# A change to a kernel

A Trainium2 kernel in raw Bass. Each change is traced through the code before it is run; then its result is given, and at the end why.

## The inputs

From the reference program:

~~~python
D_MODEL = 1024
BATCH = 1
SEQ = 256
DEPTH = 1
SB_HEADS = 8
SB_HEAD_DIM = 64
MLA_HEADS = 8
QK_NOPE_DIM = 64
QK_ROPE_DIM = 32
V_HEAD_DIM = 64
Q_LORA_RANK = 256
KV_LORA_RANK = 128
SB_WIDTH = SB_HEADS * SB_HEAD_DIM
MLA_WIDTH = MLA_HEADS * V_HEAD_DIM
D_MIX = SB_WIDTH + MLA_WIDTH
IN_COLS = 3 * SB_WIDTH + Q_LORA_RANK + KV_LORA_RANK + QK_ROPE_DIM
D_FF = 2816
CONV_WIDTH = 3
PLE_DIM = 256
Q_BLOCK = 128
ROPE_THETA = 10000.0
NORM_EPS = 1e-6
MAX_POS_OFFSET = 4096
CHUNK = 64
D_MIX_2 = D_MODEL
C_CONV = D_MIX_2 // 4
CONV_WIDTH_2 = 31
N_HEADS = 8
HEAD_DIM = 64
D_ATT = N_HEADS * HEAD_DIM
D_Q_LAT = 256
D_KV_LAT = 128
IDX_HEADS = 8
IDX_DIM = 64
TOPK_MAX = 256
C_POOL = D_MIX_2 // 4
POOL_WINDOWS = (2, 4, 8, 16)
POOL_GROUP = C_POOL // 4
N_GROUPS = 4
EXPERTS_PER_GROUP = 8
N_EXPERTS = N_GROUPS * EXPERTS_PER_GROUP
D_EXPERT = 512
MOE_BLOCK = 128
EPS = 1e-6
IN_SPLITS = (C_CONV, C_CONV, D_Q_LAT, D_KV_LAT, IDX_HEADS * IDX_DIM, IDX_DIM, IDX_HEADS, C_POOL)
def setup_inputs(seed=0):
    out = dict(first_inputs(seed))
    for name, value in second_inputs(seed + 1).items():
        if name != "x":
            out[name + "_2"] = value
    return out
def setup_inputs(seed=0):
    import zlib
    import numpy as np
    out = dict(_drawn_inputs(seed))
    spreads = {}
    factors = {'conv_b': 6.183,
     'g_ple_gate': 5.526,
     'b_ple_gate': 8.0,
     'norm1_g_2': 8.0,
     'conv_b_2': 52.749,
     'conv_ln_g_2': 8.0,
     'conv_ln_b_2': 50.986,
     'q_norm_g_2': 8.0,
     'kv_norm_g_2': 8.0,
     'w_uq_2': 3.159,
     'w_uk_2': 3.061,
     'pool_scale_2': 5.623,
     'norm2_g_2': 5.33,
     'router_g_b_2': 8.0,
     'router_e_b_2': 8.0}
    for name, (base, spread) in spreads.items():
        noise = np.random.default_rng([zlib.crc32(name.encode()), seed]).standard_normal(out[name].shape)
        drawn = base * np.exp(spread * noise) if base else spread * noise
        out[name] = __import__('jax').numpy.asarray(drawn.astype(out[name].dtype))
    for name, factor in factors.items():
        out[name] = (out[name] * factor).astype(out[name].dtype)
    return out
~~~

## The kernel

This version passes the check below. Parts that the changes do not touch are left out, as marked.

~~~python
import math
import concourse.bass as bass
from concourse import mybir
from contextlib import ExitStack
import numpy as np
F32 = mybir.dt.float32
F32R = mybir.dt.float32r
I32 = mybir.dt.int32
ALU = mybir.AluOpType
ACT = mybir.ActivationFunctionType
AX = mybir.AxisListType
S = 256
NE = 32
RING = 7
SLOT = 4096
EPS = 1e-6
BIG = 1e30
GONE = -3.4e38
OUTSIDE = -3.0e38
COLS = [
    ("g_pre_mix", 8), ("g_q_lat", 2), ("g_kv_lat", 1), ("g_grp", 8), ("g_post_mix", 8), ("g_pre_ffn", 8),
    ("conv_w", 132), ("conv_b", 44), ("g_post_ffn", 8), ("g_ple_gate", 8), ("b_ple_gate", 8), ("g_post_ple", 8),
# ... lines 23 to 25 left out
COL = {}
NCOLS = 0
# ... lines 28 to 30 left out
CONSTS = [("ident", 128), ("ntri", 128), ("ones", 128), ("rcount", 512), ("freq", 1), ("sign", 1), ("rev", 16), ("iota", 32)]
CON = {}
NCON = 0
# ... lines 34 to 36 left out
STREAMS = ["win", "wqkv", "wo", "wup", "wdown", "wple", "wgate", "modw", "win2", "wsm2", "wout2", "exps"]
class Queue:
    def __init__(self, sem, serial=False):
        self.sem, self.count, self.items, self.serial = sem, 0, [], serial
    def __call__(self, fn, *waits, inc=1):
        if self.serial and self.count:
            waits += ((self.sem, self.count),)
        waits = tuple(list(w) if isinstance(w, list) else w for w in waits)
        self.items.append((waits, fn, self.sem if inc else None, 1))
        self.count += 1 if inc else 0
        return (self.sem, self.count)
    def dma(self, fn, sem, value, *waits):
        self.items.append((waits, fn, sem, 16))
        return (sem, value)
    def emit(self, eng):
        seen = {}
        def wait(w):
            if w is None:
                return
            if isinstance(w, list):
                for x in w:
                    wait(x)
                return
            sem, v = w
            if v > seen.get(id(sem), 0):
                eng.wait_ge(sem, v)
                seen[id(sem)] = v
        for waits, fn, sem, by in self.items:
# ... lines 65 to 69 left out
def build(nc, A, out):
    with ExitStack() as ctx:
        def sb(name, shape, dt=F32):
            return ctx.enter_context(nc.sbuf_tensor(name, shape, dt))
        def sem(name):
            return ctx.enter_context(nc.semaphore(name))
        ring = sb("ring", [128, RING * SLOT])
        xT = sb("xT", [128, 2048])
        with nc.sbuf_tensor("fr_h", [128, 2048], F32R) as fr_h:
            pass
        hT = sb("hT", [128, 2048])
        sq = sb("sq", [128, 2048])
        yT = sb("yT", [128, 2048])
        with nc.sbuf_tensor("fr", [128, 17408], F32R) as fr:
# ... lines 84 to 91 left out
        ps = ctx.enter_context(nc.psum_tensor("ps", [128, 8, 512], F32))
# ... lines 93 to 96 left out
        s_out = sem("s_out")
        def load(name, dst, src, *waits):
            return sp.dma(lambda e: e.dma_start(dst, src), sem(f"s_{name}"), 16, *waits)
        def col(name, k=0, n=1):
            o = COL[name][0] + k
            return cols[:, o:o + n]
        def cn(name):
            o, n = CON[name]
            return con[:, o:o + n]
        def tile(buf, k, o=0):
            return buf[:, o + k * S:o + (k + 1) * S]
        def bank(b, lo=0, hi=512):
            return ps[:, b, lo:hi]
        uses = [0] * RING
        freed = [None] * RING
        turn = [0]
        class Slot:
            def __init__(self, src, n, extra=None):
                if extra is not None:
                    name, places, waits = extra
                    self.i, self.parts, s_, lo = None, [], sem(f"s_{name}"), 0
                    for c, dst in enumerate(places):
# ... lines 119 to 130 left out
            def ap(self, lo, n):
                if self.i is None:
                    for a, b, m in self.parts:
                        if a <= lo and lo + n <= b:
                            return m[:, lo - a:lo - a + n]
                return self.mem[:, lo:lo + n]
            def free(self, token):
                if self.i is not None:
                    freed[self.i] = token
        def stream(name, j, n=SLOT, extra=None):
            return Slot(A[name][j][:, 0:n], n, extra)
        read = [None] * 8
        nextb = [0]
        def take():
            b = nextb[0] % 8
            nextb[0] += 1
            return b
        def mm(o, l, r, start, stop, *waits, inc=0):
            return pe(lambda e: e.matmul(o, l, r, start=start, stop=stop, skip_group_check=True), *waits, inc=inc)
        def chain(o, pairs, *waits, first=True):
            n = len(pairs)
            for k, p in enumerate(pairs):
                t = mm(o, p[0], p[1], first and k == 0, k == n - 1, list(waits) if k == 0 else None,
                       p[2] if len(p) > 2 else None, inc=int(k == n - 1))
            return t
        def a_copy(o, i, *w, scale=1.0):
            return act(lambda e: e.activation(o, i, ACT.Copy, scale=scale), *w)
        def a_fn(o, i, f, *w, **kw):
            return act(lambda e: e.activation(o, i, f, **kw), *w)
        def v_copy(o, i, *w):
            return dve(lambda e: e.tensor_copy(o, i), *w)
        def v_tt(o, a, b, op, *w):
            return dve(lambda e: e.tensor_tensor(o, a, b, op), *w)
        def v_ts(o, a, s1, s2, op0, op1, *w):
            if op1 is None:
                return dve(lambda e: e.tensor_scalar(o, a, s1, None, op0), *w)
            return dve(lambda e: e.tensor_scalar(o, a, s1, s2, op0, op1), *w)
        def v_stt(o, a, s, b, op0, op1, *w):
            return dve(lambda e: e.scalar_tensor_tensor(out=o, in0=a, scalar=s, in1=b, op0=op0, op1=op1), *w)
        def p_tt(o, a, b, op, *w):
            return pool(lambda e: e.tensor_tensor(o, a, b, op), *w)
        d_g = load("g", cols[:, 0:8], A["cols"][:, 0:8])
        d_x, d_w0 = [], []
        def first_piece(i):
            return load(f"w0{i}", ring[:, 1024 * i:1024 * i + 1024], A["win"][0][:, 1024 * i:1024 * i + 1024])
        for i in range(2):
            d_x.append(load(f"x{i}", xT[:, 1024 * i:1024 * i + 1024], A["xT"][:, 1024 * i:1024 * i + 1024]))
            d_w0 += [first_piece(2 * i), first_piece(2 * i + 1)]
        turn[0] = 1
        d_cols = load("cols", cols[:, 8:NCOLS], A["cols"][:, 8:NCOLS])
# ... lines 181 to 185 left out
        t_eps = dve(lambda e: e.memset(misc[:, 0:1], EPS))
        def norm_scale(src, nt, dim, which, *waits, at=0, b=None):
            t = a_fn(sq[:, at:at + nt * S], src, ACT.Square, *waits)
            b = take() if b is None else b
            t = chain(bank(b, 0, S), [(ones, tile(sq, k, at)) for k in range(nt)], t, read[b], d_con)
            r = rb[:, which, :]
            t = a_fn(sd[:, which, :], bank(b, 0, S), ACT.Sqrt, t, t_eps, bias=eps, scale=1.0 / dim)
            read[b] = t
            return r, dve(lambda e: e.reciprocal(r, sd[:, which, :]), t)
        def group_sums(b, squares, which):
            nt = len(squares)
            for k, (x, tok) in enumerate(squares):
                q = 32 * (k % 4)
                t = mm(ps[q:q + 32, b, 0:S], ones[:, 0:32], x, k < 4, k >= nt - 4, tok, read[b] if k < 4 else None, d_con,
                       inc=int(k == nt - 1))
            return a_copy(sd[:, which, :], bank(b, 0, S), t)
        def wide_factor(b, squares, which, dim, r):
            t = group_sums(b, squares, which)
            t = mm(bank(b, S, 512), ones, sd[:, which, :], True, True, t, inc=1)
            read[b] = t = a_fn(sd[:, which, :], bank(b, S, 512), ACT.Sqrt, t, t_eps, bias=eps, scale=1.0 / (32 * dim))
            return dve(lambda e: e.reciprocal(r, sd[:, which, :]), t)
        def token_sums(b, squares, which):
            t = group_sums(b, squares, which)
            for j in range(2):
                t2 = mm(ps[:, b, S + j:S + j + 1], sd[:, which, 128 * j:128 * j + 128], ones[:, 0:1], True, True, t, inc=j)
            return t2
        def apply_norm(dst, src, gain, nt, r, t_r, *waits, at=0):
            out_t = []
            for k in range(nt):
                out_t.append(v_stt(tile(dst, k, at), tile(src, k), gain(k), r, ALU.mult, ALU.mult, t_r, d_cols, *waits))
            return out_t
        qT, kT, vS = 0, 1024, 2048
# ... lines 218 to 220 left out
        cond, modp, pA, rxo = 15104, 6144, 16384, 17152
        oT = hT
        def wide(ap, n):
            return ap.rearrange("p (o t) -> p o t", o=1).broadcast_to([128, n, ap.shape[1]])
        def by(ap, n):
            return ap.rearrange("p (n t) -> p n t", t=n)
        silu_c = misc[:, 8:16]
        t_cond = []
        def spread_cond(*waits):
            c = ar[:, cond:cond + 256]
            t = pool(lambda e: e.memset(c, 0.0), *waits)
            t_cond.append(pool(lambda e: e.tensor_copy(by(c, 32)[:, :, 0], silu_c), t, t_silu))
        cm = yT[:, 1536:1920]
        t = pool(lambda e: e.memset(cm, 0.0))
        cmv = by(cm, 128)[:, 0:3:2, :]
        t_cm = pool(lambda e: e.affine_select(out=cmv, in_=cmv, pattern=[[0, 2], [-1, 128]], base=0,
                    channel_multiplier=1, compare_op=ALU.is_ge, fill=OUTSIDE), t)
        th = []
        for k in range(8):
            th.append(v_ts(tile(hT, k), tile(xT, k), col("g_pre_mix", k), None, ALU.mult, None, d_x[k // 4], d_g))
        tsq = [a_fn(sq[:, 1024 * i:1024 * i + 1024], xT[:, 1024 * i:1024 * i + 1024], ACT.Square, d_x[i]) for i in range(2)]
        t_silu = a_fn(silu_c, col("c", 0, 8), ACT.Silu, d_cols)
        def tiles_of(w, m, nt=8, ncol=512, width=128, src=None, toks=None, at=0):
            src, toks = (hT, th) if src is None else (src, toks)
            return [(w.ap(k * ncol + m, width), tile(src, k, at), toks[k]) for k in range(nt)]
        R, R2, RS = slice(64, 96), slice(64, 128), slice(96, 128)
        pf, kk, an = ar[R2, rt:rt + S], ar[R2, rt + S:rt + 2 * S], ar[R2, rt + 2 * S:rt + 3 * S]
        t = v_copy(pf, pos_i[R2, :], d_pos)
        t = v_ts(pf, pf, con[R2, CON["freq"][0]:CON["freq"][0] + 1], None, ALU.mult, None, t, d_con)
        t_ang = t
        C1, C2 = 6.28125, float(np.float32(round((2 * math.pi - 6.28125) * 2 ** 21) / 2 ** 21))
        C3 = 2 * math.pi - C1 - C2
        MAGIC = 12582912.0
        t_tab, t_an = [], None
        for name, add, dst in (("sin", 0.0, sinT), ("cos", 0.25, cosT)):
            o = ar[R2, dst:dst + S]
            t = v_ts(kk, pf, 1.0 / (2 * math.pi), add, ALU.mult, ALU.add, t, t_ang)
            t = v_ts(kk, kk, MAGIC, MAGIC, ALU.add, ALU.subtract, t)
            t = v_stt(o, kk, -C1, pf, ALU.mult, ALU.add, t)
            t = v_stt(o, kk, -C2, o, ALU.mult, ALU.add, t)
            t = v_stt(o, kk, -C3, o, ALU.mult, ALU.add, t)
            t = v_ts(o, o, add * 2 * math.pi, 3.1415925, ALU.add, ALU.min, t)
            t = v_ts(o, o, -3.1415925, None, ALU.max, None, t)
            t_tab.append(t)
        rx0 = ar[:, rxo:rxo + S]
        b = 0
        def x_stats():
            return wide_factor(0, [(tile(sq, k), tsq[k // 4]) for k in range(8)], 0, 1024, rx0)
        for k in range(8):
            for m in range(4):
                t = mm(bank(4 + m // 2, (m % 2) * S, (m % 2) * S + S), ring[:, 512 * k + 128 * m:512 * k + 128 * m + 128], tile(hT, k),
                       k == 0 and m % 2 == 0, k == 7, d_w0[k // 2], th[k], inc=int(m == 3))
        freed[0] = t1 = t2 = t
        t_rx = x_stats()
        t_q = []
        for j, t in enumerate((t1, t2)):
            o = ar[:, qT + 512 * j:qT + 512 * j + 512]
            read[4 + j] = v_stt(by(o, S), by(bank(4 + j), S), 0.125, wide(rx0, 2), ALU.mult, ALU.mult, t, t_rx)
            t_q.append(read[4 + j])
        for i, dst in enumerate((sinT, cosT)):
            o = ar[R2, dst:dst + S]
            t_tab[i] = a_fn(o, o, ACT.Sin, t_tab[i])
        o = ar[R2, sinT:sinT + S]
        t_tab[0] = v_ts(o, o, con[R2, CON["sign"][0]:CON["sign"][0] + 1], None, ALU.mult, None, t_tab[0])
        spread_cond()
        def soft_tables():
            act(lambda e: e.preload_act_table_set("natural_log_exp_and_others"), inc=0)
        soft_tables()
        w = stream("win", 1)
        t_k = []
        for j in range(2):
            b = 6 + j
            chain(bank(b, 0, S), tiles_of(w, 256 * j), w.ready)
            t = chain(bank(b, S, 512), tiles_of(w, 256 * j + 128))
            o = ar[:, kT + 512 * j:kT + 512 * (j + 1)]
            read[b] = v_tt(by(o, S), by(bank(b), S), wide(rx0, 2), ALU.mult, t, t_rx)
            t_k.append(read[b])
        w.free(t)
        rcol = misc[:, 4:6]
        for j in range(2):
            t = mm(ps[:, 1, j:j + 1], rx0[:, 128 * j:128 * j + 128], ones[:, 0:1], True, True, t_rx, inc=j)
        read[1] = t_rc = v_ts(rcol, ps[:, 1, 0:2], 1.0 / 128, None, ALU.mult, None, t)
        def pair(buf, i, n=768):
            return ar[:, buf + (i % 2) * 768:buf + (i % 2) * 768 + n]
        def strict(ap, *w):
            v = ap.rearrange("p (h n) -> p h n", n=384)
            ts = []
            for h in range(2):
                x = v[:, h, :].rearrange("p (c t) -> p c t", t=128)[:, 0:3:2, :]
                ts.append(pool(lambda e, x=x: e.affine_select(out=x, in_=x, pattern=[[0, 2], [1, 128]], base=-1,
                               channel_multiplier=-1, compare_op=ALU.is_ge, fill=0.0), *w))
            return ts
        OB = (6, 7)
        def weighted(i, src, v, t_src, t_vv, obank):
            for par in range(2):
                h = 2 * i + par
                o = ps[64 * par:64 * par + 64, obank, (i % 2) * S:(i % 2) * S + S]
                mm(o, ar[:, v + 64 * h:v + 64 * h + 64], src[:, par * 384:par * 384 + 256], True, False,
                   t_src, t_vv, read[obank] if i % 2 == 0 else None)
                t = mm(o[:, 128:256], ar[:, v + 512 + 64 * h:v + 512 + 64 * h + 64], src[:, par * 384 + 256:par * 384 + 384],
                       False, True, inc=1)
            return t
        def two(b):
            return ps[:, b:b + 2, 0:384]
        def as2(ap):
            return ap.rearrange("p (h n) -> p h n", n=384)
        z_done, c_done, w_done, pv_done, t_sps = {}, {}, {}, {}, {}
        nones = misc[:, 128:256]
        t_no = dve(lambda e: e.memset(misc[:, 128:256], -1.0))
        def sb_scores(i):
            b = 2 * (i % 2)
            for par in range(2):
                rows = slice(64 * par, 64 * par + 64)
                k0, q0 = kT + S * i, qT + S * i
                mm(ps[:, b + par, 0:256], ar[rows, k0:k0 + 128], ar[rows, q0:q0 + S], True, True,
                   read[b], read[b + 1], t_q, t_k)
                t = mm(ps[:, b + par, 256:384], ar[rows, k0 + 128:k0 + 256], ar[rows, q0 + 128:q0 + S],
                       False, True, inc=1)
            a, l = pair(sA, i), pair(sB, i)
            t_a = a_fn(as2(a), two(b), ACT.Abs, t, z_done.get(i - 2))
            t_a = a_fn(a, a, ACT.Exp, t_a, scale=-1.0)
            t_a = a_fn(l, a, ACT.Ln, t_a, c_done.get(i - 2), bias=1.0)
            z_done[i] = t_a
            t_s = v_stt(as2(l), two(b), 0.0, as2(l), ALU.max, ALU.add, t_a)
            t_sps[i] = [strict(l, t_s), t_no, d_con]
        def sb_weights(i):
            b = 2 * (i % 2)
            l = pair(sB, i)
            for par in range(2):
                o = ps[:, b + par, :]
                x = l[:, par * 384:par * 384 + 384]
                mm(o[:, 0:256], ntri, x[:, 0:256], False, False, t_sps[i])
                mm(o[:, 256:384], ntri, x[:, 256:384], False, False)
                t = mm(o[:, 128:256], nones, x[:, 256:384], False, True, inc=1)
            c_done[i] = t
            wt = pair(wT, i)
# ... lines 357 to 359 left out
        def sb_values(i):
            pv_done[i] = weighted(i, pair(wT, i), vS, w_done[i], t_v, OB[i // 2])
        mod = misc[:, 256:304]
        t_mod, part_of = [], {}
        def mod_slot(j):
            w = stream("modw", j)
            s_, b = j // 4, 4
            for kk_ in range(2):
                k = 2 * (j % 4) + kk_
                for q in range(4):
                    t = mm(ps[32 * q:32 * q + 32, b, :], ar[:, cond + 32 * k:cond + 32 * k + 32], w.ap(2048 * kk_ + 512 * q, 512),
                           k == 0, k == 7, w.ready, t_cond[-1], read[b] if k == 0 else None, inc=int(kk_ == 1 and q == 3))
            w.free(t)
            if j % 4 == 3:
                read[b] = part_of[s_] = v_copy(ar[:, modp:modp + 512], bank(b), t, part_of.get(s_ - 1))
        def mod_total(s_):
            b = 5
            for c in range(4):
                t = mm(ps[:, b, 4 * c:4 * c + 4], ar[:, modp + 128 * c:modp + 128 * c + 128], ident[:, 0:128:32], True, True,
                       part_of[s_], read[b], inc=int(c == 3))
            part_of[s_] = t
            turned_ = ps[:, b, 0:16].rearrange("p (c q) -> p q c", q=4)
            o, mb = (x.rearrange("p (q c) -> p q c", c=4) for x in (mod[:, 16 * s_:16 * s_ + 16], col("mod_b", 16 * s_, 16)))
            read[b] = t = v_tt(o, turned_, mb, ALU.add, t, d_cols)
            t_mod.append(t)
# ... lines 385 to 387 left out
        bq, bk, bkr = 4, 5, 6
        chain(bank(bq, 0, S), tiles_of(w, 0, ncol=448), w.ready, read[bq])
        t1 = chain(bank(bq, S, 512), tiles_of(w, 128, ncol=448))
        chain(bank(bk, 0, S), tiles_of(w, 256, ncol=448), read[bk])
        t2 = chain(ps[R2, bkr, 0:S], tiles_of(w, 384, ncol=448, width=64), read[bkr])
        w.free(t2)
        lat = yT
        read[bq] = t1 = v_tt(by(lat[:, 0:512], S), by(bank(bq), S), wide(rx0, 2), ALU.mult, t1, t_rx)
# ... lines 396 to 410 left out
        for j in range(2):
            b = 7 - j
            t = chain(bank(b), [(hT[:, k * S + 128 * j:k * S + 128 * (j + 1)], w.ap(k * 512, 512), th[k]) for k in range(8)],
                      w.ready, read[b])
            read[b] = a_copy(ar[:, vS + 512 * j:vS + 512 * (j + 1)], bank(b), t, t_rc, scale=rcol[:, j:j + 1])
            t_v.append(read[b])
        w.free(t)
        r, t_r = norm_scale(lat[:, 0:512], 2, 256, 0, t1, b=4)
        r2, t_r2 = norm_scale(lat[:, 512:768], 1, 128, 1, tk, b=5, at=1024)
# ... lines 420 to 427 left out
        KVU = 2048
        t_qm, t_km, t_osb = [], [], []
        t_x2 = None
        for i in range(4):
            b = 4 + i % 2
            for par in range(2):
                h = 2 * i + par
                t = chain(bank(b, par * S, par * S + S),
                          [(w.ap(k * 1024 + 128 * h, 128), tile(ar, k, qn), t_qn[k]) for k in range(2)], w.ready, read[b])
            q2 = ar[:, qm + 512 * i:qm + 512 * i + 512]
            tq1 = a_copy(q2[0:64, :], ps[0:64, b, :], t)
            x1 = q2[R, :].rearrange("p (h t) -> p h t", t=S)
            o = rt + 2 * S
# ... lines 441 to 448 left out
            if i == 0:
                read[OB[0]] = a_copy(oT[:, 0:512], bank(OB[0]), pv_done[1])
                t_osb.append(a_fn(ar[:, 0:512], oT[:, 0:512], ACT.Square, read[OB[0]]))
            if i == 1:
                sb_weights(2)
                sb_weights(3)
        for i in range(4):
            b = 4 + i % 2
            t = chain(bank(b, 0, S), [(w.ap(KVU + 128 * i, 128), ar[:, kvn:kvn + S], t_kvn)], read[b])
            for par in range(2):
                o = ar[0:64, km + 512 * i + S * par:km + 512 * i + S * par + S]
                read[b] = a_copy(o, ps[64 * par:64 * par + 64, b, 0:S], t)
            t_km.append(read[b])
        t_vm = []
        for j in range(2):
            b = 4 + j
            t = chain(bank(b), [(ar[:, kvn + 128 * j:kvn + 128 * j + 128], w.ap(KVU + 512, 512))], read[b])
            read[b] = v_copy(ar[:, vm + 512 * j:vm + 512 * j + 512], bank(b), t)
            t_vm.append(read[b])
        w.free(t)
        sb_values(2)
        sb_values(3)
        read[OB[1]] = a_copy(oT[:, 512:1024], bank(OB[1]), pv_done[3])
        t_osb.append(a_fn(ar[:, 512:1024], oT[:, 512:1024], ACT.Square, read[OB[1]]))
        def softmax_heads(score_pair, mask_pair, scale, v, t_vv, bufs, small, fill=None):
# ... lines 474 to 476 left out
            def part1(i):
# ... lines 478 to 487 left out
                for par in range(2):
                    for lo, hi, c in ((0, 128, par), (128, 384, 2 + par)):
                        x = s[:, par * 384 + lo:par * 384 + hi]
                        te.append(a_fn(x, x, ACT.Exp, t3, bias=m[:, 4 + c:5 + c], scale=scale,
                                       accum_out=m[:, 8 + c:9 + c]))
                t4 = dve(lambda e: e.reciprocal(m[:, 12:16], m[:, 8:12]), te)
                tn = []
                for par in range(2):
                    for lo, hi, c in ((0, 128, par), (128, 384, 2 + par)):
                        x = s[:, par * 384 + lo:par * 384 + hi]
                        tn.append(v_ts(x, x, m[:, 12 + c:13 + c], None, ALU.mult, None, t4))
                ptok[i] = tn
            def part2(i):
                b = 2 * (i % 2)
                s = sbuf[i % 2]
                for par in range(2):
                    for n, lo in ((0, 0), (1, 128), (2, 256)):
                        x = s[:, par * 384 + lo:par * 384 + lo + 128]
                        o = ps[:, b + par, n * 128:n * 128 + 128]
                        t = pe(lambda e, x=x, o=o: e.transpose(o, x, ident), ptok[i], read[b], read[b + 1],
                               inc=int(par == 1 and n == 2))
                turned[i] = t
                p = pbuf[i % 2]
                read[b] = read[b + 1] = a_copy(as2(p), two(b), t, done.get(i - 2))
                turned[10 + i] = read[b]
            def part3(i):
                done[i] = weighted(i, pbuf[i % 2], v, turned[10 + i], t_vv, OB[i // 2])
            for step, i in ((1, 0), (1, 1), (0, 0), (2, 0), (0, 1), (1, 2), (3, 0), (0, 2), (2, 1), (0, 3), (1, 3), (3, 1),
                            (0, 4), (2, 2), (0, 5), (3, 2), (2, 3), (0, 6), (3, 3)):
                if step:
                    (part1, part2, part3)[step - 1](i)
                elif fill:
                    fill(i)
                if (step, i) == (3, 1):
                    yield done[1]
            yield done[3]
        def mla_scores(i, b):
            for par in range(2):
                h = 2 * i + par
                q, k = qm + S * h, km + S * h
                mm(ps[:, b + par, 0:128], ar[0:96, q:q + 128], ar[0:96, k:k + 128], True, True,
                   t_qm, t_km, t_kmr, read[b], read[b + 1])
                t = mm(ps[:, b + par, 128:384], ar[0:96, q + 128:q + 256], ar[0:96, k:k + 256], True, True, inc=1)
            t_mla[0] = t
            return t
        t_mla = [None]
        def mla_mask(i, b, s, t, t_free):
            t = v_tt(as2(s), two(b), wide(cm, 2), ALU.add, t, t_free, t_cm)
            read[b] = read[b + 1] = t
            return t
        small = misc[:, 16:48]
        tg = []
        def sb_group():
            r = rb[:, 0, :]
            t_r = wide_factor(5, [(tile(ar, k), t_osb[k // 2]) for k in range(4)], 0, 512, r)
            tg.extend(apply_norm(hT, hT, lambda k: col("g_grp", k), 4, r, t_r))
        OX, OW = (0, 2048), [4096, 5120] + [7680 + 1024 * k for k in range(6)]
        o_n, o_free, wo, th, w_o = [0], [None] * 8, {}, [None] * 8, []
        def split(src, hi, lo, low, *waits):
            t = a_copy(hi, src, *waits)
            return low(lo, src, hi.bitcast(F32), ALU.subtract, t)
        def out_low(k, t, low, *waits):
            hi, lo = (tile(fr, k, o) for o in OX)
            th[k] = split(tile(hT, k), hi, lo, low, t, t_osb, *waits)
        def out_parts(n, k, low, *waits):
            i = o_n[0] % 8
            o_n[0] += 1
            h, l = fr[:, OW[i]:OW[i] + 512], fr[:, OW[i] + 512:OW[i] + 1024]
            wo[n, k] = i, h, l, split(w_o[n].ap(512 * k, 512), h, l, low, w_o[n].ready, o_free[i], *waits)
        def mla_fill(i):
            if i == 0:
                mod_slot(0)
                mod_slot(1)
            elif i < 4:
                mod_slot(1 + i)
            elif i == 4:
                mod_total(0)
                sb_group()
            else:
                mod_slot(i)
            if i == 6:
                w_o.extend([stream("wo", j) for j in range(2)])
                for k in range(4):
                    out_low(k, tg[k], v_tt, t_mla[0])
                    out_parts(0, k, v_tt if k % 2 else p_tt, t_mla[0])
        t_om = []
        for j, t in enumerate(softmax_heads(mla_scores, mla_mask, 96 ** -0.5, vm, t_vm,
                              ((yT[:, 0:768], yT[:, 768:1536]), (ar[:, pA:pA + 768], sq[:, 1280:2048])), small, mla_fill)):
            o = oT[:, 1024 + 512 * j:1536 + 512 * j]
            read[OB[j]] = a_copy(o, bank(OB[j]), t)
            t_om.append(a_fn(sq[:, 512 * j:512 * j + 512], o, ACT.Square, read[OB[j]]))
        def row_scale(b, nt, at, dim, c, *waits):
            for j in range(2):
                for k in range(nt):
                    o = at + k * S + 128 * j
                    t = mm(ps[:, b, j:j + 1], sq[:, o:o + 128], ones[:, 0:1], j == 0 and k == 0, k == nt - 1, *waits,
                           inc=int(j == 1 and k == nt - 1))
            return row_root(b, dim, c, t)
        def row_root(b, dim, c, t, at=0):
            m = misc[:, c:c + 4]
            read[b] = t = a_fn(m[:, 0:2], ps[:, b, at:at + 2], ACT.Sqrt, t, t_eps, bias=eps, scale=1.0 / dim)
            return m[:, 2:4], dve(lambda e: e.reciprocal(m[:, 2:4], m[:, 0:2]), t)
        def over_rows(b, r, *waits):
            for j in range(2):
                t = mm(bank(b, 128 * j, 128 * j + 128), r[:, j:j + 1].broadcast_to([128, 128]), ident, True, True, *waits, inc=j)
            return t
        part, fac, mt, dg = misc[:, 56:60], misc[:, 72:78], yT, rb[:, 0, :]
        def token_square(j, n, src, *waits):
            i = 2 * j + n
            return a_fn(sq[:, 512 * i:512 * i + 512], src, ACT.Square, *waits, accum_out=part[:, i:i + 1])
        def token_diagonal(j, *waits, beside=None):
            t = v_tt(fac[:, j:j + 1], part[:, 2 * j:2 * j + 1], part[:, 2 * j + 1:2 * j + 2], ALU.add, *waits)
            if beside:
                beside()
            t = a_fn(fac[:, 2 + j:3 + j], fac[:, j:j + 1], ACT.Sqrt, t, t_eps, bias=eps, scale=1.0 / 1024)
            t = dve(lambda e: e.reciprocal(fac[:, 4 + j:5 + j], fac[:, 2 + j:3 + j]), t)
            return v_ts(dg[:, 128 * j:128 * j + 128], ident, fac[:, 4 + j:5 + j], None, ALU.mult, None, t, d_con)
        def leave(j, n, b, t, t_sq, t_mt, t_dg, *waits):
            i = 2 * j + n
            t_sq[j, n] = token_square(j, n, bank(b), t)
            def copy():
                read[b] = t_mt[j, n] = v_copy(mt[:, 512 * i:512 * i + 512], bank(b), t_sq[j, n], *waits)
            if n:
                t_dg[j] = token_diagonal(j, t_sq[j, 0], t_sq[j, 1], beside=copy)
            else:
                copy()
        def to_features(j, TB, *waits):
            out = []
            for k in range(8):
                b = TB[k // 2]
                o = (k % 2) * S + 128 * j
                t = mm(bank(b, o, o + 128), mt[:, 1024 * j + 128 * k:1024 * j + 128 * k + 128], dg[:, 128 * j:128 * j + 128], True, True,
                       read[b] if j == 0 else None, *waits, inc=k % 2)
                out += [t] if k % 2 else []
            return out
        def add_turned(TB, gain, tt):
            out = []
            for k in range(8):
                b, x = TB[k // 2], tile(xT, k)
                t = v_stt(x, bank(b, (k % 2) * S, (k % 2) * S + S), gain(k), x, ALU.mult, ALU.add, tt[0][k // 2], tt[1][k // 2], d_cols)
                read[b] = t
                out.append(t)
            return out
        def x_square(i, tx_):
            return a_fn(sq[:, i * 512:(i + 1) * 512], xT[:, i * 512:(i + 1) * 512], ACT.Square, tx_[2 * i + 1])
        def wo_part(j, n, ks):
            for k in ks:
                i, wh, wl, t_w = wo[n, k]
                xh, xl = (fr[:, o + S * k + 128 * j:o + S * k + 128 * j + 128] for o in OX)
                o = bank(2 * j + n)
                mm(o, xh, wh, k == 0, False, t_w, th[k], read[2 * j + n])
                mm(o, xl, wh, False, False)
                t = o_free[i] = mm(o, xh, wl, False, k == 7, inc=1)
            return t
        for k in range(2):
# ... lines 643 to 645 left out
        for n in range(2):
            for j in range(2):
                wo_part(j, n, range(4))
                if (j, n) == (0, 0):
                    r = rb[:, 1, :]
                    t_r = wide_factor(5, [(tile(sq, k), t_om[k // 2]) for k in range(4)], 1, 512, r)
                    for k in range(4, 8):
                        tg.append(v_stt(tile(hT, k), tile(hT, k), col("g_grp", k), r, ALU.mult, ALU.mult, t_r, t_om))
                        out_low(k, tg[k], v_tt)
            for k in range(4, 8):
                out_parts(n, k, p_tt if n and k % 2 else v_tt)
            w_o[n].free([wo[n, k][3] for k in range(8)])
        XH, XL, FH, FL, WP = 0, 2048, 4096, 9728, 15360
        wp_n, wp_free, t_oT = [0], [None] * 4, []
        def weight_parts(src, low, *waits):
            i = wp_n[0] % 4
            wp_n[0] += 1
            buf, o = (fr, WP + 1024 * i) if i < 2 else (fr_h, 1024 * (i - 2))
            h, l = buf[:, o:o + 512], buf[:, o + 512:o + 1024]
            return i, h, l, split(src, h, l, low, wp_free[i], t_oT if i >= 2 else None, *waits)
        w_up = stream("wup", 0)
        ahead = [weight_parts(w_up.ap(512 * k, 512), p_tt, w_up.ready, t_om) for k in range(2)]
        t_sq, t_mt, t_dg = {}, {}, {}
        for n in range(2):
# ... lines 670 to 672 left out
        t_oT.append(t)
        ahead += [weight_parts(w_up.ap(512 * k, 512), p_tt, w_up.ready) for k in range(2, 4)]
        TB = (6, 7, 0, 1)
        tt = [to_features(j, TB, t_dg[j], t_mt[j, 0], t_mt[j, 1]) for j in range(2)]
# ... lines 677 to 692 left out
        FB = (0, 1, 4, 5)
# ... lines 694 to 743 left out
        DB = {(0, 0): 2, (0, 1): 3, (1, 0): 6, (1, 1): 7}
# ... lines 745 to 748 left out
        def down_parts(f, n):
            return weight_parts(w_d[f // 4].ap((f % 4) * 1024 + 512 * n, 512), v_tt, w_d[f // 4].ready)
        def down(f, j, n, wh, wl, t_w):
            fh, fl = (fr[:, o + S * f + 128 * j:o + S * f + 128 * j + 128] for o in (FH, FL))
            o = bank(DB[j, n])
            mm(o, fh, wh, f == 0, False, t_w, t_f[f], read[DB[j, n]])
            mm(o, fh, wl, False, False)
            return mm(o, fl, wh, False, f == 21, inc=1)
# ... lines 757 to 779 left out
        def embed(j, n):
            b = 5 + j
            t = chain(bank(b), [(ar[:, pT + k * S + 128 * j:pT + k * S + 128 * j + 128], w_p.ap(k * 1024 + 512 * n, 512))
                                for k in range(2)], w_p.ready, d_p, read[b])
            o = eT + 1024 * j + 512 * n
            read[b] = t_e[j, n] = a_copy(ar[:, o:o + 512], bank(b), t)
            return t
        GX, GW = (4096, 6144), [8192 + 1024 * k for k in range(6)] + [WP, WP + 1024]
        w_g = [stream("wgate", n) for n in range(2)]
        g_free, wg = {}, {}
        def gate_parts(n, k):
            h, l = fr[:, GW[k]:GW[k] + 512], fr[:, GW[k] + 512:GW[k] + 1024]
            wg[n, k] = h, l, split(w_g[n].ap(512 * k, 512), h, l, p_tt if n == 0 or k % 2 else v_tt, w_g[n].ready, t_down, g_free.get(k))
        embed(0, 0)
        TB = (0, 1, 2, 3)
# ... lines 795 to 797 left out
        t_x, th = [], []
        def gate_low(k):
            hi, lo = (tile(fr, k, o) for o in GX)
            t = a_fn(hi, tile(xT, k), ACT.Copy, t_x[k], t_down, scale=col("g_ple_gate", k))
            th.append(v_stt(lo, tile(xT, k), col("g_ple_gate", k), hi.bitcast(F32), ALU.mult, ALU.subtract, t))
# ... lines 803 to 822 left out
        ZB = {(0, 0): 6, (1, 0): 7, (0, 1): 0, (1, 1): 1}
        t_gz, t_sq, t_dg = {}, {}, {}
        def gate(j, n, k):
            wh, wl, t_w = wg[n, k]
            xh, xl = (fr[:, o + S * k + 128 * j:o + S * k + 128 * j + 128] for o in GX)
            o = bank(ZB[j, n])
            mm(o, xh, wh, k == 0, False, t_w, th[k], read[ZB[j, n]])
            mm(o, xl, wh, False, False)
            t_gz[j, n] = g_free[k] = mm(o, xh, wl, False, k == 7, inc=1)
# ... lines 832 to 856 left out
        TB = (2, 3, 6, 7)
# ... lines 858 to 864 left out
        def modulated(part_scale, part_shift, gain):
            gc = misc[:, 64:72]
            t_g = v_stt(gc, mod[:, 8 * part_scale:8 * part_scale + 8], 1.0, col(gain, 0, 8), ALU.add, ALU.mult, t_mod)
            o = []
            for k in range(8):
                t = v_stt(tile(hT, k), tile(xT, k), gc[:, k:k + 1], bank(3, 0, S), ALU.mult, ALU.mult, t_over, t_g, t_gz[1, 1])
                o.append(a_fn(tile(hT, k), tile(hT, k), ACT.Identity, t, bias=mod[:, 8 * part_shift + k:8 * part_shift + k + 1]))
            read[3] = t
            return o
# ... lines 874 to 882 left out
        th = modulated(1, 0, "norm1_g")
# ... lines 884 to 901 left out
        t_cp = {}
        def taps(lo, hi):
            for k in range(lo, hi):
                o = ar[:, wT + S * (k % 6):wT + S * (k % 6) + S]
                t = a_fn(o, upad[:, 1, k:k + S], ACT.Copy, t_cp.get(k - 6), scale=col("conv_k2", 31 + k))
                t_c[1] = t_cp[k] = p_tt(acc[1], acc[1], o, ALU.add, t, t_c[1])
# ... lines 908 to 961 left out
        def top_rounds(n):
            for _ in range(n):
                for c, (lo, hi) in enumerate(((0, 128), (128, 384))):
                    x, m = wk[:, lo:hi], m8[:, 8 * c:8 * c + 8]
                    tw[c] = dve(lambda e, x=x, m=m: e.max(m, x), tw[c])
                for c, (lo, hi) in enumerate(((0, 128), (128, 384))):
                    x, m = wk[:, lo:hi], m8[:, 8 * c:8 * c + 8]
                    tw[c] = dve(lambda e, x=x, m=m: e.match_replace(x, m, x, GONE), tw[c])
# ... lines 970 to 1004 left out
        UQ, UK, UV, RW = 0, 1024, 2048, 2560
# ... lines 1006 to 1038 left out
        def pview(o, c):
            return ar[:, o:o + 272 * c].rearrange("p (c t) -> p c t", t=272)
# ... lines 1041 to 1047 left out
        for lo, src, c in ((0, p2, 0), (64, p4, 0), (0, p8, 1), (64, p16, 1)):
# ... lines 1049 to 1062 left out
        def dsa_scores(i, b):
            for par in range(2):
                q = qabs + S * (2 * i + par)
                mm(ps[:, b + par, 0:128], ar[:, q:q + 128], ar[:, ckvn:ckvn + 128], True, True,
                   t_qa[i], t_ckv, read[b], read[b + 1])
                t = mm(ps[:, b + par, 128:384], ar[:, q + 128:q + 256], ar[:, ckvn:ckvn + 256], True, True, inc=1)
            return t
        def dsa_mask(i, b, s, t, t_free):
            m2 = ma.rearrange("p (o n) -> p o n", o=1).broadcast_to([128, 2, 384])
            t = v_tt(as2(s), two(b), m2, ALU.add, t, t_free, t_ma)
            read[b] = read[b + 1] = t
            return t
        w_2 = [stream("wout2", j) for j in range(2)]
        mixed, started = [None] * 8, set()
        def wout2(i, ks, last=False):
            b = 4 + i
            for n in range(2):
                for k in ks:
                    t = mm(bank(b, n * S, n * S + S), w_2[i // 2].ap(k * 512 + 256 * (i % 2) + 128 * n, 128), tile(yT, k),
                           b not in started, last and k == ks[-1], w_2[i // 2].ready, mixed[k], read[b],
                           inc=int(n == 1 and k == ks[-1]))
                    started.add(b)
            return t
# ... lines 1086 to 1105 left out
        OB = (6, 7)
# ... lines 1107 to 1113 left out
        LG, ST = 0, 1
        tt, t_lg, t_sq = [], None, {}
        act(lambda e: e.preload_act_table_set("sqrt_and_others"), inc=0)
        def tile_logits(k):
            for j in range(2):
                o = k * S + 128 * j
                t = mm(ps[:, LG, 36 * j:36 * j + 36], xT[:, o:o + 128], rwg[:, 36 * k:36 * k + 36], k == 0 and j == 0, k == 7,
                       tt[k], t_rwg, read[LG], inc=j)
            return t
        t_sums = {}
        def tile_squares(k):
            q = 32 * (k % 4)
            t_sums[k] = mm(ps[q:q + 32, ST, 0:S], ones[:, 0:32], tile(sq, k % 4), k < 4, k >= 4, t_sq[k], read[ST], inc=1)
            return t_sums[k]
        place = {k: (4 + k // 2, S * (k % 2)) for k in range(4)}
        place.update({4: (6, 0), 5: (2, 0), 6: (7, 0), 7: (3, 0)})
        def wout2_tile(k, ks):
            b, o = place[k]
            for kk_ in ks:
                t = mm(bank(b, o, o + S), w_2[k // 4].ap(kk_ * 512 + 256 * (k // 2 % 2) + 128 * (k % 2), 128), tile(yT, kk_),
                       b not in started, kk_ == ks[-1], w_2[k // 4].ready, mixed[kk_], read[b], inc=int(kk_ == ks[-1]))
                started.add(b)
            return t
        def residual(k, t):
            b, o = place[k]
            x = tile(xT, k)
            read[b] = t = v_stt(x, bank(b, o, o + S), mod[:, 16 + k:17 + k], x, ALU.mult, ALU.add, t, t_mod)
            tt.append(t)
            t_sq[k] = a_fn(tile(sq, k % 4), x, ACT.Square, t, t_rc, t_sums.get(k - 4))
# ... lines 1143 to 1169 left out
        TOKB = (2, 3, 4, 5)
        def token_major(n):
            b = TOKB[n]
            for c in range(4):
                k = 4 * (n % 2) + c
                x = xT[:, k * S + 128 * (n // 2):k * S + 128 * (n // 2) + 128]
                t = pe(lambda e, b=b, c=c, x=x: e.transpose(ps[:, b, 128 * c:128 * c + 128], x, ident), read[b], tt[k],
                       inc=int(c == 3))
            return t
# ... lines 1179 to 1188 left out
        YB = (4, 5, 6, 7)
        def over_tokens(i):
            for c in range(4):
                k = 4 * (i % 2) + c
                mm(bank(YB[i], 128 * c, 128 * c + 128), xT[:, k * S + 128 * (i // 2):k * S + 128 * (i // 2) + 128], ident,
                   c == 0, False, tt[k], read[YB[i]])
# ... lines 1195 to 1198 left out
        def alloc(n):
            nonlocal go
            o = ar[:, go:go + 2 * n].rearrange("p (j n) -> p j n", n=n)
            go += 2 * n
            return o
        def rmax(x, *t):
            m = alloc(1)
            return m, dve(lambda e: e.tensor_reduce(m[:, :, 0], x, AX.X, ALU.max), *t)
        def bc(m, n):
            return m.broadcast_to([128, 2, n])
        def first_max(p, n, t):
            m, t = rmax(p, t)
            k = alloc(n)
            t1 = v_tt(k, p, bc(m, n), ALU.is_equal, t)
            rv = cn("rev")[:, 0:n].rearrange("p (o n) -> p o n", o=1).broadcast_to([128, 2, n])
            t1 = v_tt(k, k, rv, ALU.mult, t1)
            m2, t1 = rmax(k, t1)
            return m, k, v_tt(k, k, bc(m2, n), ALU.is_equal, t1), t
# ... lines 1217 to 1223 left out
        def four(ap):
            return ap.rearrange("p j (g e) -> p j g e", e=8)
        def over(ap):
            return ap.rearrange("p j (o e) -> p j o e", o=1).broadcast_to([128, 2, 4, 8])
# ... lines 1228 to 1237 left out
        low = misc[:, 16:48]
# ... lines 1239 to 1243 left out
        S_, SG = 512, 1024
# ... lines 1245 to 1247 left out
        def choice(base, g):
            o = base + 256 * (g % 2)
            return ar[:, o:o + 256].rearrange("p (j n) -> p j n", j=2)
        def choose(g):
            t_S[g] = []
            for j in range(2):
                o = choice(S_, g)[:, j, :].rearrange("p (e c) -> p e c", c=32)
                k, nth, t = ((key[:, j, 4 * g:4 * g + 4], cn("iota"), t_key) if g else
                             (ps[:, rk, 32 * j:32 * j + 4], low, [t_rk0, t_low]))
                kb = k.rearrange("p (e o) -> p e o", o=1).broadcast_to([128, 4, 32])
                t_S[g].append(v_tt(o, kb, nth.rearrange("p (o c) -> p o c", o=1).broadcast_to([128, 4, 32]), ALU.is_equal, t,
                                   t_taken.get(g - 2), t_SG.get(g - 2)))
# ... lines 1260 to 1265 left out
        def weigh(g):
            t_SG[g] = []
            for j in range(2):
                o, x = (choice(base, g)[:, j, :].rearrange("p (e c) -> p e c", c=32) for base in (SG, S_))
                gb = G[:, j, 4 * g:4 * g + 4].rearrange("p (e o) -> p e o", o=1).broadcast_to([128, 4, 32])
                t_SG[g].append(pool(lambda e, o=o, x=x, gb=gb: e.tensor_tensor(o, x, gb, ALU.mult), tG, t_S[g],
                                    t_turned.get(g - 2)))
# ... lines 1273 to 1286 left out
        def spread_row(o, c):
            for n in range(2):
                b = 2 + n
                for k in range(4 * n, 4 * n + 4):
                    t = mm(bank(b, 128 * (k % 4), 128 * (k % 4) + 128), c[:, k:k + 1].broadcast_to([128, 128]), ident, True, True,
                           t_mod, read[b], inc=int(k % 4 == 3))
                read[b] = a_copy(ar[:, o + 512 * n:o + 512 * n + 512], bank(b), t)
                t_rows.append(read[b])
# ... lines 1295 to 1342 left out
        def expert_slot(j):
            return placed[j] if j in placed else stream("exps", j)
# ... lines 1345 to 1417 left out
        def column_place(c, q, k):
            return 1024 * q + 256 * k if c < 3 else 512 * q + 128 * k
        def last_columns(i, lo, n, at, ready):
            b = 2 + i % 2
            for k in range(4):
# ... lines 1423 to 1442 left out
        def write_rows(act, dve, sp, done, t_sq, *waits):
            parts = part.rearrange("p (j i) -> p j i", i=8)[:, :, 0:5]
            t = dve(lambda e: e.tensor_reduce(whole[:, 0:2], parts, AX.X, ALU.add), t_sq[0], t_sq[1])
            t = act(lambda e: e.activation(whole[:, 2:4], whole[:, 0:2], ACT.Sqrt, bias=eps, scale=1.0 / 1024), t, t_eps)
            t_r = dve(lambda e: e.reciprocal(whole[:, 4:6], whole[:, 2:4]), t)
            for j in range(2):
                for n in range(2):
                    o = 1024 * j + 512 * n
                    t = dve(lambda e, j=j, n=n, o=o: e.scalar_tensor_tensor(
                        out=sq[:, o:o + 512], in0=bank(YB[2 * j + n]), scalar=whole[:, 4 + j:5 + j],
                        in1=ar[:, FROW + 512 * n:FROW + 512 * n + 512], op0=ALU.mult, op1=ALU.mult), t_r, t_rows, *waits)
                    sp.dma(lambda e, o=o: e.dma_start(out[:, o:o + 512], sq[:, o:o + 512]), done, 16, t)
# ... lines 1455 to 1461 left out
            def slot(j):
                i = turn[0] % RING
                turn[0] += 1
                uses[i] += 1
                dst = ring[:, i * SLOT:(i + 1) * SLOT]
                return i, sp.dma(lambda e: e.dma_start(dst, A["exps"][j]), o_ring[i], 16 * uses[i], freed[i])
            def omm(o, l, r, start, stop, *waits, inc=0):
                return pe(lambda e: e.matmul(o, l, r, start=start, stop=stop, skip_group_check=True), *waits, inc=inc)
# ... lines 1470 to 1561 left out
        def branch(mine, over):
            def run(e):
                e.wait_ge(*t_flag)
                reg = e.alloc_register()
                e.reg_load(reg, flag[0:1, 0:1])
                with e.If_ne(reg, 0):
                    for s_, n in ends:
                        e.wait_ge(s_, n)
                    over.emit(e)
                    e.wait_ge(*t_end)
            mine.items.append(((), run, None, 0))
# ... lines 1573 to 1576 left out
        def _(e):
            sp.emit(e)
            e.wait_ge(s_out, 64)
        @block.tensor
        def _(e):
            pe.emit(e)
        @block.vector
        def _(e):
            dve.emit(e)
        @block.scalar
        def _(e):
            act.emit(e)
        @block.gpsimd
        def _(e):
            pool.emit(e)
def _feat(a):
    t, k = a.shape
    return np.ascontiguousarray(a.T.reshape(k // 128, 128, t).transpose(1, 0, 2).reshape(128, -1))
def _rows(w):
    k, n = w.shape
    return w.reshape(k // 128, 128, n).transpose(1, 0, 2)
def _slots(parts):
    out = np.zeros((len(parts), 128, SLOT), np.float32)
    for i, w in enumerate(parts):
        x = _rows(w).reshape(128, -1)
        out[i, :, :x.shape[1]] = x
    return out
def lay_out(I):
    L = {k: np.asarray(v) for k, v in I.items()}
# ... lines 1606 to 1608 left out
    A = {}
# ... lines 1610 to 1613 left out
    def c128(v):
        return v.reshape(-1, 128).T
    parts = {
        "g_pre_mix": c128(L["g_pre_mix"]), "g_q_lat": c128(L["g_q_lat"]), "g_kv_lat": c128(L["g_kv_lat"]),
        "g_grp": np.concatenate([c128(L["g_grp_sb"]), c128(L["g_grp_mla"])], 1),
        "g_post_mix": c128(L["g_post_mix"]), "g_pre_ffn": c128(L["g_pre_ffn"]),
        "conv_w": np.concatenate([c128(L["conv_w"][i]) for i in range(3)], 1), "conv_b": c128(L["conv_b"]),
        "g_post_ffn": c128(L["g_post_ffn"]), "g_ple_gate": c128(L["g_ple_gate"]), "b_ple_gate": c128(L["b_ple_gate"]),
# ... lines 1622 to 1674 left out
        lo = 64 * (g % 2)
# ... lines 1676 to 1689 left out
def kernel(**inputs):
# ... lines 1691 to 1694 left out
    for name, a in lay_out(inputs).items():
        a = np.ascontiguousarray(a)
        arrays[f"in_{name}"] = a
        aps[name] = nc.dram_tensor(f"in_{name}", a.shape, mybir.dt.from_np(a.dtype), kind="ExternalInput").ap()
    out = nc.dram_tensor("out_0", (128, 2048), F32, kind="ExternalOutput").ap()
# ... lines 1700 to 1704 left out
~~~

## The check

Each version is built for the chip and then run in the instruction-level simulator with its race detector on. The run must end, and the outputs must be finite and agree with the reference within bounds. A version can fail by a data race, a semaphore race, a deadlock, NaN or inf, wrong values, a read of memory that it has not written, or a refusal by the build. The simulator fills memory that was never written with NaN and refuses most reads of bytes that still belong to an earlier tile. The race detector takes semaphore waits and drains, with what follows from them, as order. Queue order serves between TensorE's matmuls and transposes, except in the row-tile case below; on another engine it does not order a compute instruction's write after an earlier compute instruction's read, whatever the distance. It also counts as data races, when nothing orders them, two engines on one PSUM bank and 32-partition quadrant, reads included; two matmuls from different row tiles of one tiling mode into one bank and quadrant; and two Pool instructions in which different Q7 cores both read or both write the same 16 partitions, the cores being counted from each operand's start partition. A wait on an engine's compute instruction covers its earlier compute instructions. Most reads of SBUF or PSUM bytes last written under another tensor's name are refused, padding included.

## Change 1, to the kernel above

~~~diff
--- before.py
+++ after.py
@@ -266,10 +266,38 @@
         b = 0
         def x_stats():
             return wide_factor(0, [(tile(sq, k), tsq[k // 4]) for k in range(8)], 0, 1024, rx0)
+        IX, IW = (7680, 9728), [3072, 4096, 5120, 6144]
+        i_n, i_free = [0], [None] * 4
+        def split(src, hi, lo, low, *waits):
+            t = a_copy(hi, src, *waits)
+            return low(lo, src, hi.bitcast(F32), ALU.subtract, t)
+        def in_parts(src, low, *waits):
+            i = i_n[0] % 4
+            i_n[0] += 1
+            h, l = fr[:, IW[i]:IW[i] + 512], fr[:, IW[i] + 512:IW[i] + 1024]
+            return i, h, l, split(src, h, l, low, i_free[i], *waits)
+        def in_products(k, parts, places):
+            i, wh, wl, t_w = parts
+            xh, xl = (tile(fr, k, o) for o in IX)
+            for m, (o, width) in enumerate(places):
+                c = slice(128 * m, 128 * m + width)
+                mm(o, wh[:, c], xh, k == 0 and m % 2 == 0, False, t_w, t_in[k])
+                mm(o, wh[:, c], xl, False, False)
+                t = mm(o, wl[:, c], xh, False, k == 7, inc=int(m == len(places) - 1))
+            i_free[i] = t
+            return t
+        t_in, first = [], {}
         for k in range(8):
-            for m in range(4):
-                t = mm(bank(4 + m // 2, (m % 2) * S, (m % 2) * S + S), ring[:, 512 * k + 128 * m:512 * k + 128 * m + 128], tile(hT, k),
-                       k == 0 and m % 2 == 0, k == 7, d_w0[k // 2], th[k], inc=int(m == 3))
+            t_in.append(split(tile(hT, k), tile(fr, k, IX[0]), tile(fr, k, IX[1]), v_tt, th[k]))
+            if k >= 2:
+                first[k] = in_parts(ring[:, 512 * k:512 * k + 512], p_tt if k % 2 else v_tt, d_w0[k // 2])
+        for k in range(8):
+            if k < 2:
+                for m in range(4):
+                    t = mm(bank(4 + m // 2, (m % 2) * S, (m % 2) * S + S), ring[:, 512 * k + 128 * m:512 * k + 128 * m + 128], tile(hT, k),
+                           k == 0 and m % 2 == 0, k == 7, d_w0[k // 2], th[k], inc=int(m == 3))
+            else:
+                t = in_products(k, first[k], [(bank(4 + m // 2, (m % 2) * S, (m % 2) * S + S), 128) for m in range(4)])
         freed[0] = t1 = t2 = t
         t_rx = x_stats()
         t_q = []
@@ -288,14 +316,15 @@
         soft_tables()
         w = stream("win", 1)
         t_k = []
+        for k in range(8):
+            p = in_parts(w.ap(512 * k, 512), p_tt if k % 4 == 3 else v_tt, w.ready)
+            t = in_products(k, p, [(bank(6 + m // 2, (m % 2) * S, (m % 2) * S + S), 128) for m in range(4)])
+        w.free(t)
         for j in range(2):
             b = 6 + j
-            chain(bank(b, 0, S), tiles_of(w, 256 * j), w.ready)
-            t = chain(bank(b, S, 512), tiles_of(w, 256 * j + 128))
             o = ar[:, kT + 512 * j:kT + 512 * (j + 1)]
             read[b] = v_tt(by(o, S), by(bank(b), S), wide(rx0, 2), ALU.mult, t, t_rx)
             t_k.append(read[b])
-        w.free(t)
         rcol = misc[:, 4:6]
         for j in range(2):
             t = mm(ps[:, 1, j:j + 1], rx0[:, 128 * j:128 * j + 128], ones[:, 0:1], True, True, t_rx, inc=j)
@@ -543,9 +572,6 @@
             tg.extend(apply_norm(hT, hT, lambda k: col("g_grp", k), 4, r, t_r))
         OX, OW = (0, 2048), [4096, 5120] + [7680 + 1024 * k for k in range(6)]
         o_n, o_free, wo, th, w_o = [0], [None] * 8, {}, [None] * 8, []
-        def split(src, hi, lo, low, *waits):
-            t = a_copy(hi, src, *waits)
-            return low(lo, src, hi.bitcast(F32), ALU.subtract, t)
         def out_low(k, t, low, *waits):
             hi, lo = (tile(fr, k, o) for o in OX)
             th[k] = split(tile(hT, k), hi, lo, low, t, t_osb, *waits)
~~~

### Trace

1. Hunks in order.
   - Hunk 1a adds `IX`, `IW`, `i_n`, `i_free` and moves `split` up. It adds `in_parts` (Activation copy, then a DVE or Pool subtract, into `fr`) and `in_products` (three matmuls per output tile).
   - Hunk 1b replaces the first projection loop. It now splits `hT` into `fr` 7680..11775, splits `ring` tiles k=2..7 into `fr` 3072..7167, and multiplies into banks 4 and 5.
   - Hunk 2 rewrites `win` slot 1 into banks 6 and 7 through the same helpers, and moves `w.free(t)` up.
   - Hunk 3 drops the old `split` definition.

2. Name scope and signature. `split(src, hi, lo, low, *waits)` is the same body, defined earlier in the same function, so `out_low`, `out_parts` and `weight_parts` still find it. The low half goes through `v_tt(o, a, b, op, *w)` or `p_tt`, with arguments `lo, src, hi.bitcast(F32), ALU.subtract, t`, which match. No Pool operand is in PSUM: `src` is `ring` or a stream slot, and `lo` and `hi` are in `fr`. Legal.

3. Splitting `hT`. For k=0, Activation copies `tile(hT,0)` to `fr[7680:7936]` after `th[0]`, and DVE writes `fr[9728:9984]` after that copy. For k=7 the ranges are 9472..9727 and 11520..11775. The two arrays abut without overlapping. Every k has its own columns, so no rotation occurs here. Matmuls for k>=2 wait `t_in[k]`, the DVE token, which follows the Activation copy. This part closes.

4. Does the weight rotation hold in the first projection? The lines are `i = i_n[0] % 4`, `i_n[0] += 1`, and `split(src, h, l, low, i_free[i], *waits)`. `i_free` starts as `[None] * 4` and is set only by `i_free[i] = t` in `in_products`. The first loop runs k=0..7 and calls `in_parts` for k>=2. No `in_products` call occurs until the second loop. By hand:
   - k=2: i=0, columns 3072..4095, wait `None`.
   - k=3: i=1, 4096..5119, `None`.
   - k=4: i=2, 5120..6143, `None`.
   - k=5: i=3, 6144..7167, `None`.
   - k=6: i=0, 3072..4095 again, and `i_free[0]` is still `None`.
   - k=7: i=1, 4096..5119 again, `i_free[1]` is `None`.
   Six parts share four places, and the last two reuse places whose readers have not yet been recorded.

5. Could the list be read late, so that the value arrives at emission? `i_free[i]` is an argument expression, so the element `None` is passed, not the list. `Queue.__call__` stores the waits tuple at once, and it copies lists with `list(w)`. In `emit`, `wait` returns on `None`. No wait comes from this argument.

6. Does another wait order k=6's overwrite after k=2's readers? The Activation copy for k=6 into `fr[3072:3584]` waits only `d_w0[3]`, a DMA token. The Activation items before it in this loop are the `hT` copy for k=6, which waits `th[6]`, and the copies for k=0..5, which wait `th` or DMA tokens. The `th` values come from DVE instructions queued before every low subtract, so a wait on `th[6]` says nothing about the k=2 subtract.

7. The readers of that place for k=2 are two.
   - The low subtract for k=2 (k%2==0, so `v_tt`) reads `hi` 3072..3583 on DVE, after the k=2 Activation copy. Nothing makes Activation wait for this DVE token before its k=6 copy.
   - The PE matmuls `in_products(2, first[2], ...)` read `wh` 3072..3583 and `wl` 3584..4095. They wait `t_w` of k=2 and `t_in[2]`, and these are earlier than the k=6 writes, so PE may read before, during or after them.
   The k=6 low subtract writes 3584..4095 on DVE, and it is likewise unordered with the PE read of `wl` for k=2.

8. Is any path through PE or the bank hiding an order? The first matmul is k=0 in fp32 and waits `d_w0[0]` and `th[0]`. Activation has no wait on PE anywhere before the k=6 copy. `x_stats` and its Activation items are queued after. So the write by Activation and the reads by DVE and PE are unordered in both directions. The Trainium skill's overview page says that engines have their own instruction streams and synchronise only through semaphores, so queue position across engines gives nothing. The conflict is present in every schedule as an unordered pair.

9. The same holds for k=7 against k=3: place 1, where k=3's subtract is on Pool (`p_tt`) and the k=7 Activation copy waits only `d_w0[3]`. The finding therefore covers two places. If timing puts the overwrite first, products 2 and 3 would use the weights of 6 and 7, which would also give wrong numbers.

10. PSUM flags in the first projection. `start` is true only for k=0, m=0 and m=2, on banks 4 and 5. The skill's PSUM page states that such a matmul clears the bits of the whole bank on the quadrants it writes, so m=1 and m=3 overwrite first and then accumulate. For k>=2 `in_products` passes `start` false, and its third matmul carries k==7 as stop. Correct sums, if the weights were right.

11. Second projection. `i_n` is 6 on entry, so k=0 takes place 2, whose `i_free[2]` was set by `in_products(4)`. Then k=1 takes 3 (set by k=5), k=2 takes 0 (set by k=6), and k=3 takes 1 (set by k=7). Here each `in_products` follows its `in_parts`, so k=4 finds place 2 set by this loop's k=0. The rotation is sound here. The bank 6 and 7 starts at k=0, m=0 and m=2 also hold.

12. `w.free(t)` and `freed[0]`: the matmuls up to the last wait `t_w` of their parts, which follow the Activation and subtract reads of the ring slot, so freeing on the PE token covers these readers. The removed `w.ready` wait on `chain` moves into `in_parts`, closing that.

13. `fr` columns 3072..7167 and 7680..11775 against `ar` regions: the offsets for `sA`, `sB`, `wT`, `qm`, `km`, `rt`, `sinT` and `cosT` are in left-out lines, so overlap with the early tables cannot be judged. The known `cond` 15104, `rxo` 17152 and `vS` 2048..3071 are clear. `modp` 6144 is written only after later PE work.

14. Weighing. The certain fault is the reuse of places 0 and 1 within the first preparation loop with an unset `i_free`. It is unordered on any schedule, between Activation writes and DVE, Pool and PE reads. Wrong values are only a possible result of it, and a detector of races meets it first. No deadlock appears, since the fault is a missing wait. The forecast is a data race.

Verdict before the run: it fails with a data race (chance of passing: 3 in 100).

### Result

The version failed with a data race.

~~~text
RaceCondition: Single-core race (core 0)
WRITE(fr) without proper synchronization with prior op WRITE(fr) which is Activation instruction #7, but this WRITE is only synchronized with Activation instructions through #0.
Prior Instruction I-10995 : ACT Activation wait:S[s_w01]>=16 out=[dt.float32r@fr_set+3072:[[17408, 128], [1, 512]]] in=[dt.float32@ring_set+1024:[[28672, 128], [1, 512]], 0, 1, 0] func=ActivationFunctionType.Copy  update:S[s_act]++1
Current Instruction I-11009 : ACT Activation wait:S[s_w03]>=16 out=[dt.float32r@fr_set+3072:[[17408, 128], [1, 512]]] in=[dt.float32@ring_set+3072:[[28672, 128], [1, 512]], 0, 1, 0] func=ActivationFunctionType.Copy  update:S[s_act]++1
~~~

## Trying a fix

Step 4 found this fault. Instruction #7, waiting only `s_w01` at 16, is the k=2 copy from `ring` 1024 into `fr` 3072. The current one, waiting `s_w03` at 16, is the k=6 copy from `ring` 3072 into the same place, with `i_free[0]` still `None`. Preparing parts 6 and 7 after products 2 and 3 supplies the missing PE tokens.

~~~diff
--- before.py
+++ after.py
@@ -290,5 +290,5 @@
         for k in range(8):
             t_in.append(split(tile(hT, k), tile(fr, k, IX[0]), tile(fr, k, IX[1]), v_tt, th[k]))
-            if k >= 2:
+            if 2 <= k < 6:
                 first[k] = in_parts(ring[:, 512 * k:512 * k + 512], p_tt if k % 2 else v_tt, d_w0[k // 2])
         for k in range(8):
@@ -299,4 +299,7 @@
             else:
                 t = in_products(k, first[k], [(bank(4 + m // 2, (m % 2) * S, (m % 2) * S + S), 128) for m in range(4)])
+                if k < 4:
+                    n = k + 4
+                    first[n] = in_parts(ring[:, 512 * n:512 * n + 512], p_tt if n % 2 else v_tt, d_w0[n // 2])
         freed[0] = t1 = t2 = t
         t_rx = x_stats()
~~~

Parts 2 to 5 fill the four places. Parts 6 and 7 now wait for products 2 and 3, whose PE tokens also follow both subtracts, so every reader is covered. Products 2 and 3 need nothing from those later parts, so no cycle forms. The second projection still enters with `i_n` at 6 and all tokens set. The remaining risk is an overlap of `fr` with tables whose offsets are left out; later printed uses of these columns make a clear layout likely. Chance of passing: 88 in 100.

The patched version passed the check.

The run confirms that delaying parts 6 and 7 until products 2 and 3 are queued cures the fault for the check; the patched version was not run on a chip. The patch also orders the DVE, Pool and PE reads of places 0 and 1. It gives up preparing those two parts ahead of every product. The table offsets stayed a guess at left-out lines, though the clean run met no conflict there.

## Why change 1 failed

The message takes the second write as "only synchronized with Activation instructions through #0", so a place in the Activation queue is not order for it. A wait or an explicit drain has to supply that order, and the wait meant for it, `i_free[i]`, was still `None`; in the patch it is the PE token, which also covers the readers on the other engines. Before the change these lines were protected because no rotating place existed here: the matmuls read `ring` and `hT` directly, and nothing rewrote them while they were read.

On a chip. This kernel was not run on a chip.

The trace in hindsight. The forecast of a data race was right, and by the right cause; steps 4 and 5 decided it. Steps 7 and 14 name the later Activation write against DVE, Pool and PE reads, while the message reports first a pair of Activation writes. The reads are unordered in the failing version as well by the code, but the message does not name them. The patched version orders both places, so the wrong values that step 9 feared have no such cause there. Step 13 rested on left-out lines; the patched version ran clean, which settles its doubt for this check.

To carry over, for the check. When a rotating buffer's free token is passed by value, trace the calls in program order and check that the reader which sets the token is queued before the place comes round again, or that another wait orders the overwrite, counting places against items prepared ahead.
